# A change to a kernel

A Trainium2 kernel in raw Bass. Each change is traced through the code before it is run; then its result is given, and at the end why.

## The inputs

From the reference program:

~~~python
D_MODEL = 1024
BATCH = 1
SEQ = 128
DEPTH = 1
DEC_BATCH = 1
DEC_SEQ = 1024
PAST_LEN = 128
GRID_W = 64
D_MIX = D_MODEL
D_POOL = D_MIX // 2
D_LRU = D_MIX - D_POOL
D_IN = D_POOL + 2 * D_LRU
POOL_WINDOWS = (2, 4, 8, 16)
N_POOL_GROUPS = len(POOL_WINDOWS)
POOL_GROUP_W = D_POOL // N_POOL_GROUPS
N_LRU_HEADS = 8
LRU_HEAD_DIM = D_LRU // N_LRU_HEADS
CONV_W = 4
CONV_LEFT = CONV_W // 2
LRU_C = 8.0
N_EXPERTS = 16
EC_FACTOR = 2
D_EXPERT = 1024
N_MOD = 6
EPS = 1e-6
kernel_name = "hybrid_pool_rglru_ec_diffusion_step"
_drawn_inputs = setup_inputs
def setup_inputs(seed: int = 0) -> dict:
    key = jax.random.key(seed)
    ks = jax.random.split(key, 32)
    f32 = jnp.float32
    nrm = lambda k, shape, s: jax.random.normal(k, shape, f32) * s
    u = jax.random.uniform(ks[20], (DEPTH, 2, D_LRU), f32, 0.9, 0.999)
    sig = u ** (1.0 / LRU_C)
    lam = jnp.log(sig) - jnp.log1p(-sig)
    return {
        'x_prompt': nrm(ks[0], (BATCH, SEQ, D_MODEL), 1.0),
        'x_sample': nrm(ks[1], (DEC_BATCH, DEC_SEQ, D_MODEL), 1.0),
        'state_rglru': nrm(ks[2], (DEC_BATCH, DEPTH, 2, D_LRU), 0.5),
        'c': nrm(ks[3], (DEC_BATCH, D_MODEL), 1.0),
        'c_ctx': nrm(ks[4], (D_MODEL,), 1.0),
        'w_mod': nrm(ks[5], (DEPTH, D_MODEL, N_MOD * D_MODEL), 0.5 * D_MODEL ** -0.5),
        'b_mod': nrm(ks[6], (DEPTH, N_MOD * D_MODEL), 0.01),
        'g_norm_mix': 1.0 + nrm(ks[7], (DEPTH, D_MODEL), 0.02),
        'g_norm_ffn': 1.0 + nrm(ks[8], (DEPTH, D_MODEL), 0.02),
        'w_in': nrm(ks[9], (DEPTH, D_MODEL, D_IN), D_MODEL ** -0.5),
        'w_pool': nrm(ks[10], (DEPTH, N_POOL_GROUPS, POOL_GROUP_W, POOL_GROUP_W), POOL_GROUP_W ** -0.5),
        'pool_scale': 0.5 + nrm(ks[11], (DEPTH, D_POOL), 0.1),
        'w_conv': nrm(ks[12], (DEPTH, CONV_W, D_LRU), CONV_W ** -0.5),
        'b_conv': nrm(ks[13], (DEPTH, D_LRU), 0.01),
        'w_gate_a': nrm(ks[14], (DEPTH, 2, N_LRU_HEADS, LRU_HEAD_DIM, LRU_HEAD_DIM), LRU_HEAD_DIM ** -0.5),
        'b_gate_a': nrm(ks[15], (DEPTH, 2, N_LRU_HEADS, LRU_HEAD_DIM), 0.01),
        'w_gate_x': nrm(ks[16], (DEPTH, 2, N_LRU_HEADS, LRU_HEAD_DIM, LRU_HEAD_DIM), LRU_HEAD_DIM ** -0.5),
        'b_gate_x': nrm(ks[17], (DEPTH, 2, N_LRU_HEADS, LRU_HEAD_DIM), 0.01),
        'lru_lambda': lam,
        'w_out': nrm(ks[18], (DEPTH, D_MIX, D_MODEL), D_MIX ** -0.5),
        'w_router': nrm(ks[19], (DEPTH, D_MODEL, N_EXPERTS), D_MODEL ** -0.5),
        'w_exp_gate': nrm(ks[21], (DEPTH, N_EXPERTS, D_MODEL, D_EXPERT), D_MODEL ** -0.5),
        'w_exp_up': nrm(ks[22], (DEPTH, N_EXPERTS, D_MODEL, D_EXPERT), D_MODEL ** -0.5),
        'w_exp_down': nrm(ks[23], (DEPTH, N_EXPERTS, D_EXPERT, D_MODEL), D_EXPERT ** -0.5),
        'g_final': 1.0 + nrm(ks[24], (D_MODEL,), 0.02),
    }
def setup_inputs(seed=0):
    import zlib
    import numpy as np
    out = dict(_drawn_inputs(seed))
    spreads = {}
    factors = {'state_rglru': 2.879,
     'g_norm_mix': 5.114,
     'g_norm_ffn': 8.0,
     'pool_scale': 2.851,
     'b_gate_a': 8.0,
     'b_gate_x': 8.0,
     'g_final': 2.857}
    for name, (base, spread) in spreads.items():
        noise = np.random.default_rng([zlib.crc32(name.encode()), seed]).standard_normal(out[name].shape)
        drawn = base * np.exp(spread * noise) if base else spread * noise
        out[name] = __import__('jax').numpy.asarray(drawn.astype(out[name].dtype))
    for name, factor in factors.items():
        out[name] = (out[name] * factor).astype(out[name].dtype)
    return out
~~~

## The kernel

This version passes the check below. Parts that the changes do not touch are left out, as marked.

~~~python
from contextlib import ExitStack
import numpy as np
import concourse.bass as bass
from concourse import mybir
D = 1024
P = 128
KC = D // P
N_LAT, N_CTX = 1024, 128
T = N_LAT + N_CTX
NT = T // P
CTX_TILE = NT - 1
SEG = T // 3
GRID_W, GRID_H = 64, N_LAT // 64
PAD = 8
PW = GRID_W + 2 * PAD
PH = GRID_H + 2 * PAD
NG = 4
LC = 4
CONV_W = 4
NE, CAP_L, CAP_C = 16, 128, 16
CAP = CAP_L + CAP_C
EPS = 1e-6
UW = 256
UN = KC * UW
RAW = 6
TILES_A = 4
SPLIT = 4
UPE = 12
ROWS = {}
_at = 0
for _name, _n in (("b_mod", 48), ("g_mix", 8), ("g_ffn", 8), ("c", 8), ("c_ctx", 8), ("pool_scale", 4),
                  ("w_conv", 16), ("b_conv", 4), ("b_gate_a", 8), ("b_gate_x", 8), ("lam", 8)):
    ROWS[_name] = (_at, _at + _n)
    _at += _n
assert _at == P
SHIFT1, SCALE1, GATE1, SHIFT2, SCALE2, GATE2 = (8 * i for i in range(6))
NMOD1, NMOD2 = 8, 16
def hybrid_step_kernel(nc, x_prompt, x_sample, state_rglru, c, c_ctx, w_mod, b_mod, g_norm_mix, g_norm_ffn,
                       w_in, w_pool, pool_scale, w_conv, b_conv, w_gate_a, b_gate_a, w_gate_x, b_gate_x,
                       lru_lambda, w_out, w_router, w_exp_gate, w_exp_up, w_exp_down, g_final,
                       identity, inv_count, y_prompt, y_sample, new_state):
    f32, f32r, u32 = mybir.dt.float32, mybir.dt.float32r, mybir.dt.uint32
    ACT = mybir.ActivationFunctionType
    ALU = mybir.AluOpType
    AX = mybir.AxisListType
# ... lines 46 to 53 left out
    JOB = {j: n for n, j in enumerate(j for j in order if j[0] != "M")}
    NJOBS = len(JOB)
    POOL_ORDER = (3, 2, 1, 0)
    IN_CHUNK = {"P": 0, "L": 4, "E": 8}
    units = [("mod", u) for u in range(NMOD1)]
    for j in order:
        if j[0] == "M":
            units.append(("mod", NMOD1 + j[1]))
        elif j[0] in IN_CHUNK:
            u = ("in", (IN_CHUNK[j[0]] + j[1]) // 2)
            if u not in units:
                units.append(u)
    units += [("out", u) for u in range(D // UW)]
    UNIT = {u: n for n, u in enumerate(units)}
    OUT0 = UNIT[("out", 0)]
    MOE0 = len(units)
    def slot(n):
        return n % RAW
    def loads(n):
        return 16 * (n // RAW + 1)
    h_rows = nc.dram_tensor("h_rows", [T, D], f32).ap()
    y_rows = nc.dram_tensor("y_rows", [T, D], f32).ap()
    ctx = ExitStack()
    phase1, phase2, moe = ExitStack(), ExitStack(), ExitStack()
    def sb(name, shape, dt=f32, stack=ctx):
        return stack.enter_context(nc.sbuf_tensor(name, shape, dt))
    def sem(name):
        return ctx.enter_context(nc.semaphore(name))
    with ctx:
        ps = ctx.enter_context(nc.psum_tensor("ps", [P, 8, 512], f32))
# ... lines 84 to 106 left out
        probs = sb("probs", [P, NT, NE])
        g_lat, i_lat = sb("g_lat", [CAP_L, NE]), sb("i_lat", [CAP_L, NE], u32)
        g_ctx, i_ctx = sb("g_ctx", [CAP_C, NE]), sb("i_ctx", [CAP_C, NE], u32)
        last_ctx = sb("last_ctx", [CAP_C, 1], u32)
        gi_lat, gi_ctx = sb("gi_lat", [CAP_L, 1], u32), sb("gi_ctx", [CAP_C, 1], u32)
        si_lat, si_ctx = sb("si_lat", [CAP_L, 1], u32), sb("si_ctx", [CAP_C, 1], u32)
        sg_lat, sg_ctx = sb("sg_lat", [CAP_L, 1]), sb("sg_ctx", [CAP_C, 1])
        with ExitStack() as over:
            y_lo = sb("y_lo", [P, KC, T], f32r, stack=over)
# ... lines 116 to 129 left out
        UL, UC = 2, N_LAT + 5
# ... lines 131 to 139 left out
        NI = GRID_W + GRID_H + N_CTX
# ... lines 141 to 154 left out
        aff_w = [sb(f"aff_w{i}", [NE, max(TILES_A * P, N_LAT - TILES_A * P)], stack=phase2) for i in range(2)]
        top_a, top_ai, top_af = sb("top_a", [NE, CAP_L], stack=phase2), sb("top_ai", [NE, CAP_L], u32, stack=phase2), sb("top_af", [NE, CAP_L], stack=phase2)
        top_b, top_bi = sb("top_b", [NE, CAP_L], stack=phase2), sb("top_bi", [NE, CAP_L], u32, stack=phase2)
        rev_b, rev_bf = sb("rev_b", [NE, CAP_L], stack=phase2), sb("rev_bf", [NE, CAP_L], stack=phase2)
        pair, pair_d = sb("pair", [CAP_L, 4, NE], stack=phase2), sb("pair_d", [CAP_L, 2, NE], stack=phase2)
        top_c, top_ci, top_cf = sb("top_c", [NE, CAP_C], stack=phase2), sb("top_ci", [NE, CAP_C], u32, stack=phase2), sb("top_cf", [NE, CAP_C], stack=phase2)
        phase2.close()
        phase1.close()
        split = sb("split", [P, SPLIT, 2, KC, UW], f32r, stack=moe)
        sb("g2_kept", [P, 2 * D], stack=moe)
        x_l = sb("x_l", [CAP_L, D], stack=moe)
        x_c = sb("x_c", [CAP_C, D], stack=moe)
        xt = sb("xt", [P, KC, 2, CAP], f32r, stack=moe)
        gate_f = sb("gate_f", [P, 2, 2, CAP], stack=moe)
        gate_s = sb("gate_s", [P, 2, 2, CAP], stack=moe)
        up_f = sb("up_f", [P, 2, CAP], stack=moe)
        hid_f = sb("hid_f", [P, 2, 2, CAP], stack=moe)
        hid = sb("hid", [P, KC, 2, CAP], f32r, stack=moe)
        down = sb("down", [P, KC, CAP], stack=moe)
        o_l = sb("o_l", [CAP_L, D], stack=moe)
        o_c = sb("o_c", [CAP_C, D], stack=moe)
        junk2 = sb("junk2", [P, D], stack=moe)
        g_fin = sb("g_fin", [P, D], stack=moe)
# ... lines 178 to 189 left out
        lam_act, lam_dve, rate_ready = sem("lam_act"), sem("lam_dve"), sem("rate_ready")
        pads_ready, up_ready, conv_done = sem("pads_ready"), sem("up_ready"), sem("conv_done")
        decay_ready, scan_done, gelu_used = sem("decay_ready"), sem("scan_done"), sem("gelu_used")
        box_ready, pooled = sem("box_ready"), sem("pooled")
        diag_ready, rows_spread, rows_kept = sem("diag_ready"), sem("rows_spread"), sem("rows_kept")
        state_turned, state_kept, state_stored = sem("state_turned"), sem("state_kept"), sem("state_stored")
        act_step, dve_step, pool_step = sem("act_step"), sem("dve_step"), sem("pool_step")
        w_out_hi, w_out_lo, y_out_hi, y_out_lo = (sem("w_out_hi"), sem("w_out_lo"), sem("y_out_hi"), sem("y_out_lo"))
        mix_done, mix_read, x1_ready = sem("mix_done"), sem("mix_read"), sem("x1_ready")
        sq2_ready, rstd2_ready, xn2_ready, hn2_ready = sem("sq2_ready"), sem("rstd2_ready"), sem("xn2_ready"), sem("hn2_ready")
        h_stored = [sem(f"h_stored_{i}") for i in range(2)]
        y_stored = [sem(f"y_stored_{i}") for i in range(2)]
        hn2_turned, hn2_t_ready, logits_done = sem("hn2_turned"), sem("hn2_t_ready"), sem("logits_done")
        max_ready, exp_ready, probs_ready = sem("max_ready"), sem("exp_ready"), sem("probs_ready")
        probs_turned, aff_ready = sem("probs_turned"), sem("aff_ready")
        top_ready, top_turned, routed = sem("top_ready"), sem("top_turned"), sem("routed")
        gi_ready, gathered, x_turned, xt_hi, xt_lo = (sem("gather_index_ready"), sem("gathered"), sem("x_turned"),
                                                      sem("xt_hi"), sem("xt_lo"))
        hi_done, lo_done, unit_done = sem("hi_done"), sem("lo_done"), sem("unit_done")
        psum_read, silu_done, mul_done = sem("psum_read"), sem("silu_done"), sem("mul_done")
        hid_hi, hid_lo = sem("hid_hi"), sem("hid_lo")
        rows_turned, out_scaled, scattered = sem("rows_turned"), sem("out_scaled"), sem("scattered")
        si_ready, ctx_scaled = sem("scatter_index_ready"), sem("ctx_scaled")
        paused = sem("paused")
        y_loaded = [sem(f"y_loaded_{t}") for t in range(NT)]
        g_fin_loaded = sem("g_fin_loaded")
        rows_back, sum_ready = sem("rows_back"), sem("sum_ready")
        sq4_ready, rstd4_ready, last_ready, last_stored = (sem("sq4_ready"), sem("rstd4_ready"), sem("last_ready"),
                                                           sem("last_stored"))
        sq3_ready, rstd3_ready, end_ready, stored = sem("sq3_ready"), sem("rstd3_ready"), sem("end_ready"), sem("stored")
        SMALL = 16 * 11
        END_STEP = 8
        def tile(s):
            return slice(TILES[s] * P, (TILES[s] + 1) * P)
        LAG = 3
        def vec(name):
            a, b = ROWS[name]
            return vecs[:, a:b]
        def stream(t):
            return 1 if t == CTX_TILE else 0
        def unit_source(kind, u):
            w = {"mod": w_mod, "in": w_in, "out": w_out}[kind]
            return w[0, :, u * UW:(u + 1) * UW].rearrange("(k p) n -> p k n", p=P)
        def x_tile(t):
            return x_prompt[0, :, :] if t == CTX_TILE else x_sample[0, t * P:(t + 1) * P, :]
        def y_end(t):
            a = t % 2 * (KC // 2)
            return raw[:, slot(MOE0 + (UPE - RAW) + t // 2), a:a + KC // 2, :].rearrange("p k n -> p (k n)")
        def out_tile(t):
            return y_prompt[0, :, :] if t == CTX_TILE else y_sample[0, t * P:(t + 1) * P, :]
        TILES = list(range(NT - 1)) + [CTX_TILE]
# ... lines 241 to 245 left out
        EARLY_ROWS = ("c", "c_ctx", "g_mix", "g_ffn", "pool_scale")
        block = ctx.enter_context(nc.Block())
        @block.sync
        def _(sp):
            def wait_used(n):
                kind, u = units[n]
                if kind == "mod" and u < NMOD1:
                    sp.wait_ge(mods_done, u + 1)
                elif kind == "mod":
                    sp.wait_ge(part_ready, u - NMOD1 + 1)
                else:
                    sp.wait_ge(job_done, 1 + max(JOB[(x, k)] for x, a in IN_CHUNK.items() for k in range(4)
                                                 if (a + k) // 2 == u))
            def load_unit(n):
                kind, u = units[n]
                if n >= RAW:
                    wait_used(n - RAW)
                sp.dma_start(raw[:, slot(n), :, :], unit_source(kind, u)).then_inc(loaded[slot(n)], 16)
            for name, (a, b) in ROWS.items():
                if name not in EARLY_ROWS:
                    sp.dma_start(rows_in[a:b, :], sources[name].rearrange("(r n) -> r n", n=P)).then_inc(rows_loaded, 16)
            for n in range(MOE0):
                load_unit(n)
            def load_residual(s):
                if s >= 2:
                    sp.wait_ge(x1_ready, s - 1)
                else:
                    sp.wait_ge(scan_done, 2 * LC)
                    sp.wait_ge(job_read, NJOBS)
                    sp.wait_ge(gelu_used, LC)
                    sp.wait_ge(pooled, NG)
                sp.dma_start(x_res[:, s % 2, :], x_tile(TILES[s])).then_inc(res_loaded[s % 2], 16)
            EXPERTS = {"g": w_exp_gate, "u": w_exp_up, "d": w_exp_down}
            def load_expert(e, j):
                kind, k = ("gu"[j % 2], j // 2) if j < 8 else ("d", j - 8)
                first = not isinstance(e, int)
                w = EXPERTS[kind]
                src = w[0, bass.ds(e, 1), :, k * UW:(k + 1) * UW] if first else w[0, e:e + 1, :, k * UW:(k + 1) * UW]
                sp.dma_start(raw[:, slot(MOE0 + j), :, :], src.rearrange("o (k p) n -> p (o k) n", p=P))\
                  .then_inc(loaded[slot(MOE0 + j)], 16)
            for s in range(NT):
                load_residual(s)
            for j in range(UPE):
                if j < RAW:
                    sp.wait_ge(mix_done, NT)
# ... lines 291 to 293 left out
            with sp.Fori(1, NE) as e:
                for j in range(UPE):
                    sp.wait_ge(lo_done, e * UPE + (j - RAW + 1))
                    load_expert(e, j)
            sp.dma_start(g_fin[:, :], g_final.partition_broadcast(P)).then_inc(g_fin_loaded, 16)
            sp.wait_ge(scattered, 32 * (NE - 1))
            for t in range(NT + 4):
                if t < NT:
                    if t % 2 == 0:
                        sp.wait_ge(lo_done, (NE - 1) * UPE + (UPE - RAW) + t // 2 + 1)
                    sp.dma_start(y_end(t), y_rows[t * P:(t + 1) * P, :]).then_inc(y_loaded[t], 16)
                if t >= 4:
# ... lines 306 to 311 left out
        def _(act):
            steps = [0]
            def link(ins):
                ins.then_inc(act_step, 1)
                steps[0] += 1
                act.wait_ge(act_step, steps[0])
# ... lines 318 to 336 left out
            def bank_parts(j, dst):
                for n in range(3):
                    yield ps[:, 3 * (j % 2) + n, 0:SEG], dst[:, n * SEG:(n + 1) * SEG]
            for job in order:
# ... lines 341 to 344 left out
                if kind == "x":
# ... lines 346 to 348 left out
                    for n, (a, b, s) in enumerate(((0, 512, 0), (512, N_LAT, 0), (N_LAT, T, 1))):
                        last_i = act.activation(h_t[:, k, a:b], ps[:, 3 * (j % 2) + n, 0:b - a], ACT.Identity,
                                                scale=scale_a[:, k, s:s + 1], bias=mod[:, SHIFT1 + k, s:s + 1])
                    last_i.then_inc(job_read, 1)
                elif kind == "L":
                    if k == 0:
# ... lines 355 to 358 left out
                    b = 3 * (j % 2)
                    act.activation(up[:, UL:UL + SEG], ps[:, b, 0:SEG], ACT.Copy)
                    act.activation(up[:, UL + SEG:UL + 2 * SEG], ps[:, b + 1, 0:SEG], ACT.Copy)
                    act.activation(up[:, UL + 2 * SEG:UL + N_LAT], ps[:, b + 2, 0:N_LAT - 2 * SEG], ACT.Copy)
                    act.activation(up[:, UC:UC + N_CTX], ps[:, b + 2, N_LAT - 2 * SEG:SEG], ACT.Copy).then_inc(job_read, 1)
                elif kind == "P":
                    q = POOL_ORDER.index(k)
# ... lines 366 to 369 left out
                    for n in range(3):
                        rows = (SEG if n < 2 else N_LAT - 2 * SEG) // GRID_W
                        at = n * SEG // GRID_W
                        act.activation(pad_l[:, q % 2, at:at + rows, PAD:PAD + GRID_W],
                                       ps[:, 3 * (j % 2) + n, 0:rows * GRID_W].rearrange("p (r w) -> p r w", w=GRID_W),
                                       ACT.Copy)
                    act.activation(pad_c[:, q % 2, PAD:PAD + N_CTX], ps[:, 3 * (j % 2) + 2, N_LAT - 2 * SEG:SEG],
                                   ACT.Copy).then_inc(job_read, 1)
                elif kind == "E":
                    if k > 0:
# ... lines 380 to 383 left out
                    for src, dst in bank_parts(j, gelu):
                        last_i = act.activation(dst, src, ACT.Gelu_apprx_tanh)
                    last_i.then_inc(job_read, 1)
                elif kind == "G":
                    _, k, r, ax = job
                    d = 2 * k + r
                    m = r * LC + k
                    if ax == 0:
# ... lines 392 to 394 left out
                        for src, dst in bank_parts(j, r_a):
                            last_i = act.activation(dst, src, ACT.Sigmoid, bias=vec("b_gate_a")[:, m:m + 1])
                        last_i.then_inc(job_read, 1)
                    else:
                        act.wait_ge(job_done, j + 1)
                        for src, dst in bank_parts(j, i_b):
                            last_i = act.activation(dst, src, ACT.Sigmoid, bias=vec("b_gate_x")[:, m:m + 1])
                        last_i.then_inc(job_read, 1)
                        act.wait_ge(rate_ready, 1)
                        act.wait_ge(job_read, JOB[("G", k, r, 0)] + 1)
# ... lines 405 to 407 left out
                elif kind == "O":
                    act.wait_ge(job_done, j + 1)
                    for src, dst in bank_parts(j, y_t[:, k, :]):
                        last_i = act.activation(dst, src, ACT.Copy, scale=vec("pool_scale")[:, k:k + 1])
                    last_i.then_inc(job_read, 1)
            for q in range(16):
                v, s, h = q // 4, q // 2 % 2, q % 2
                dst = bc[:, v, s, :] if v < 3 else g2[:, s, :]
                act.wait_ge(rows_spread, q + 1)
                act.activation(dst[:, 512 * h:512 * h + 512], ps[:, 6 + q % 2, :], ACT.Copy).then_inc(rows_kept, 1)
                if q % 4 == 1:
                    u = q // 4
# ... lines 420 to 424 left out
                    act.wait_ge(loaded[slot(OUT0 + u)], loads(OUT0 + u))
                    act.activation(w_hi[:, u, :, :], raw[:, slot(OUT0 + u), :, :], ACT.Copy).then_inc(w_out_hi, 1)
            def mixer_high(s):
                if s >= 2:
                    act.wait_ge(mix_done, s - 1)
                act.activation(y_hi[:, s % 2, :, 0:P], y_t[:, :, tile(s)], ACT.Copy).then_inc(y_out_hi, 1)
            act.wait_ge(gelu_used, LC)
            act.wait_ge(part_ready, NMOD2)
            mixer_high(0)
            mixer_high(1)
            for s in range(NT + 1):
# ... lines 436 to 447 left out
                if s < NT:
                    act.wait_ge(rstd2_ready, s + 1)
                    act.activation(hn2[:, s % 2, :], x1[:, s % 2, :], ACT.Copy, scale=rstd[:, 1, s:s + 1])\
                       .then_inc(xn2_ready, 1)
                    if s + 2 < NT:
# ... lines 453 to 456 left out
                    for h in range(2):
                        last_i = act.activation(hn2_t[:, s % 2, 4 * h:4 * h + 4, :],
                                                ps[:, 4 + h, :].rearrange("p (k n) -> p k n", k=4), ACT.Copy)
                    last_i.then_inc(hn2_t_ready, 1)
            def split_high(e, j):
                m = e * UPE + j
                load_base = e * (16 * UPE // RAW)
                act.wait_ge(loaded[slot(MOE0 + j)], load_base + loads(MOE0 + j))
                if not (isinstance(e, int) and e == 0 and j < SPLIT):
                    act.wait_ge(unit_done, m + (1 - SPLIT))
                act.activation(split[:, j % SPLIT, 0, :, :], raw[:, slot(MOE0 + j), :, :], ACT.Copy).then_inc(hi_done, 1)
            def hidden_high(e, k):
                act.wait_ge(mul_done, e * 4 + (k + 1))
                if not (isinstance(e, int) and e == 0):
                    act.wait_ge(unit_done, e * UPE)
                act.activation(hid[:, 2 * k:2 * k + 2, 0, :], hid_f[:, k % 2, :, :], ACT.Copy).then_inc(hid_hi, 1)
            def after_product(e, j):
                if j < 8 and j % 2 == 0:
                    k = j // 2
                    act.wait_ge(psum_read, e * UPE + (j + 1))
                    if not (isinstance(e, int) and e == 0 and k < 2):
                        act.wait_ge(mul_done, e * 4 + (k - 1))
                    act.activation(gate_s[:, k % 2, :, :], gate_f[:, k % 2, :, :], ACT.Silu).then_inc(silu_done, 1)
                    if k > 0:
                        hidden_high(e, k - 1)
                elif j == 7:
                    hidden_high(e, 3)
            def input_high(e):
                act.wait_ge(x_turned, e + 1)
                for h in range(2):
                    act.activation(xt[:, 4 * h:4 * h + 4, 0, 0:CAP_L], ps[:, 6 + h, :].rearrange("p (k n) -> p k n", k=4),
                                   ACT.Copy)
                act.activation(xt[:, :, 0, CAP_L:CAP], ps[:, 0, 0:KC * CAP_C].rearrange("p (k n) -> p k n", k=KC),
                               ACT.Copy).then_inc(xt_hi, 1)
            def expert(e, is_first, is_last):
                for j in range(UPE):
                    if not (is_first and j < LAG):
                        split_high(e, j)
                    if j >= LAG:
                        after_product(e, j - LAG)
                    if j == 7 + LAG and not is_last:
                        input_high(e + 1)
                    if is_last and j >= END_STEP:
                        last_norm(j - END_STEP)
            def last_norm(t):
                act.wait_ge(y_loaded[t], 16)
                if t > 0:
                    act.wait_ge(sq3_ready, t)
                act.activation(junk2[:, :], y_end(t), ACT.Square, accum_out=sumsq[:, 2, t:t + 1]).then_inc(sq3_ready, 1)
            act.wait_ge(hn2_ready, NT)
            act.wait_ge(mix_done, NT)
            for j in range(LAG):
                split_high(0, j)
            input_high(0)
# ... lines 511 to 513 left out
            expert(NE - 1, False, True)
            for t in range(UPE - END_STEP, NT):
                last_norm(t)
            act.wait_ge(sq3_ready, NT)
# ... lines 518 to 520 left out
            act.wait_ge(sq4_ready, 1)
            act.activation(junk2[0:CAP_C, :], x_c[:, :], ACT.Square, accum_out=sumsq[0:CAP_C, 3, 1:2]).then_inc(sq4_ready, 1)
        @block.gpsimd
        def _(pool):
            steps = [0]
            def link(ins):
                ins.then_inc(pool_step, 1)
                steps[0] += 1
                pool.wait_ge(pool_step, steps[0])
# ... lines 530 to 532 left out
            def root(norm, t, ready, done, n=P):
                pool.wait_ge(ready, t + 1)
                x = rstd[0:n, norm, t:t + 1]
                link(pool.tensor_scalar(x, sumsq[0:n, norm, t:t + 1], 1.0 / D, EPS, ALU.mult, ALU.add))
                pool.tensor_tensor(x, x, half[0:n, :], ALU.pow).then_inc(done, 1)
# ... lines 538 to 556 left out
            def doubling(g, first, middle, final, take, size):
                spans, a, b = [], 0, size
                for s in range(g, -1, -1):
                    spans.insert(0, (a, b))
                    h = max(1, 2 ** (s - 1))
                    a, b = a - h, b + h
                src = first
                for s, (a, b) in enumerate(spans):
                    left, right = (1, 0) if s == 0 else (2 ** (s - 1), 2 ** (s - 1))
                    dst = final if s == g else take(middle[s % 2], a, b)
                    link(pool.tensor_tensor(dst, take(src, a - left, b - left), take(src, a + right, b + right), ALU.add))
                    src = middle[s % 2]
            def along_row(buf, a, b):
                return buf[:, :, PAD + a:PAD + b]
            def along_column(buf, a, b):
                return buf[:, PAD + a:PAD + b, :]
            def along_line(buf, a, b):
                return buf[:, PAD + a:PAD + b]
# ... lines 575 to 599 left out
            def pause(before):
                if not (isinstance(before, int) and before == 0):
                    pool.wait_ge(paused, before)
                pool.tensor_tensor(spare[:, 1:2], spare[:, 0:1], spare[:, 0:1], ALU.add).then_inc(paused, 1)
            def gather(e, paused_before):
                if not (isinstance(e, int) and e == 0):
                    pool.wait_ge(x_turned, e)
                pool.wait_ge(gi_ready, e + 1)
                pause(paused_before)
                pool.indirect_dma_start(x_l[:, :], None, h_rows, bass.IndirectOffsetOnAxis(ap=gi_lat[:, :], axis=0))\
                    .then_inc(gathered, 16)
                pool.indirect_dma_start(x_c[:, :], None, h_rows, bass.IndirectOffsetOnAxis(ap=gi_ctx[:, :], axis=0))\
                    .then_inc(gathered, 16)
            def scatter(e, paused_before):
                pool.wait_ge(out_scaled, e + 1)
                pause(paused_before)
                pool.indirect_dma_start(y_rows, bass.IndirectOffsetOnAxis(ap=si_lat[:, :], axis=0), o_l[:, :], None,
                                        compute_op=ALU.add).then_inc(scattered, 16)
                pool.indirect_dma_start(y_rows, bass.IndirectOffsetOnAxis(ap=si_ctx[:, :], axis=0), o_c[:, :], None,
                                        compute_op=ALU.add).then_inc(scattered, 16)
                pool.wait_ge(scattered, e * 32 + 32)
# ... lines 621 to 628 left out
            pool.indirect_dma_start(x_l[:, :], None, y_rows, bass.IndirectOffsetOnAxis(ap=gi_lat[:, :], axis=0))\
                .then_inc(rows_back, 16)
            pool.indirect_dma_start(x_c[:, :], None, y_rows, bass.IndirectOffsetOnAxis(ap=gi_ctx[:, :], axis=0))\
                .then_inc(rows_back, 16)
            for t in range(NT):
                root(2, t, sq3_ready, rstd3_ready)
            root(3, 0, sq4_ready, rstd4_ready)
            root(3, 1, sq4_ready, rstd4_ready, CAP_C)
            pool.wait_ge(stored, 16 * NT)
            pool.wait_ge(last_ready, 1)
# ... lines 639 to 642 left out
            pause(2 * NE + 1)
            pool.indirect_dma_start(y_prompt[0], bass.IndirectOffsetOnAxis(ap=last_ctx[:, :], axis=0), x_c[:, :], None)\
                .then_inc(last_stored, 16)
        @block.vector
        def _(dve):
            steps = [0]
            def link(ins):
                ins.then_inc(dve_step, 1)
                steps[0] += 1
                dve.wait_ge(dve_step, steps[0])
# ... lines 653 to 675 left out
            def add_bias(a, b):
                v = vecs[:, a:b].unsqueeze(2).broadcast_to([P, b - a, 2])
                link(dve.tensor_tensor(mod[:, a:b, :], ps[:, 6, 2 * a:2 * b].rearrange("p (k s) -> p k s", s=2), v, ALU.add))
            def one_plus_scale(a, g):
                return dve.scalar_tensor_tensor(out=scale_a[:, :, :], in0=mod[:, a:a + KC, :], scalar=1.0,
                                                in1=vec(g).unsqueeze(2).broadcast_to([P, KC, 2]),
                                                op0=ALU.add, op1=ALU.mult)
# ... lines 683 to 688 left out
            SEQS = ((UL, 0, N_LAT), (UC, N_LAT, N_CTX))
# ... lines 690 to 718 left out
                    def run(x):
                        x = x[:, a:b]
                        return x if r == 0 else x[:, ::-1]
# ... lines 722 to 730 left out
            def pooling(g):
# ... lines 732 to 742 left out
                link(dve.tensor_tensor(dc, box_c[g % 2][:, PAD:PAD + N_CTX], inv[:, g, GRID_W + GRID_H:NI], ALU.mult))
                dve.tensor_tensor(dc, dc, pad_c[:, q % 2, PAD:PAD + N_CTX], ALU.subtract).then_inc(pooled, 1)
            def gated(k):
                dve.wait_ge(job_read, JOB[("E", k)] + 1)
                dve.tensor_tensor(y_t[:, LC + k, :], y_t[:, LC + k, :], gelu[:, 0:T], ALU.mult).then_inc(gelu_used, 1)
# ... lines 748 to 809 left out
            def out_weight_low(u):
                dve.wait_ge(w_out_hi, u + 1)
                dve.tensor_tensor(w_lo[:, u, :, :], raw[:, slot(OUT0 + u), :, :], w_hi[:, u, :, :].bitcast(f32),
                                  ALU.subtract).then_inc(w_out_lo, 1)
            def mixer_low(s):
                dve.wait_ge(y_out_hi, s + 1)
                dve.tensor_tensor(y_lo[:, :, tile(s)], y_t[:, :, tile(s)], y_hi[:, s % 2, :, 0:P].bitcast(f32), ALU.subtract)\
                   .then_inc(y_out_lo, 1)
            dve.wait_ge(mods_done, NMOD1 + NMOD2)
# ... lines 819 to 838 left out
            def top_round(aff, work, best, index, n, rounds):
                src = aff if n == 0 else work[(n - 1) % 2]
                link(dve.max(best[:, 8 * n:8 * n + 8], src))
                ins = dve.max_index(index[:, 8 * n:8 * n + 8], best[:, 8 * n:8 * n + 8], src)
                if n < rounds - 1:
                    link(dve.match_replace(work[n % 2], best[:, 8 * n:8 * n + 8], src, -1.0))
                else:
                    link(ins)
            ROUNDS = CAP_L // 8
            done = [0]
            def rounds(n):
                for m in range(done[0], min(done[0] + n, 2 * ROUNDS)):
                    if m < ROUNDS:
                        top_round(aff_a[:, :], [w[:, 0:TILES_A * P] for w in aff_w], top_a, top_ai, m, ROUNDS)
                    else:
                        top_round(aff_b[:, :], [w[:, 0:N_LAT - TILES_A * P] for w in aff_w], top_b, top_bi, m - ROUNDS, ROUNDS)
                    done[0] += 1
            def softmax_max(t):
                dve.wait_ge(logits_done, t + 1)
                dve.tensor_reduce(logit_max[:, t:t + 1], ps[:, 6, 0:NE], AX.X, ALU.max, negate=True).then_inc(max_ready, 1)
            def softmax_rows(t):
                dve.wait_ge(exp_ready, t + 1)
                link(dve.reciprocal(prob_inv[:, t:t + 1], prob_sum[:, t:t + 1]))
                dve.tensor_scalar(probs[:, t, :], probs[:, t, :], prob_inv[:, t:t + 1], None, ALU.mult)\
                   .then_inc(probs_ready, 1)
            def affinities(t):
                dve.wait_ge(probs_turned, t + 1)
                a = TILES[t] * P
                dst = (aff_c[:, :] if TILES[t] == CTX_TILE else aff_a[:, a:a + P] if TILES[t] < TILES_A else
                       aff_b[:, a - TILES_A * P:a - TILES_A * P + P])
                dve.tensor_copy(dst, ps[0:NE, 7, 0:P]).then_inc(aff_ready, 1)
                dve.wait_ge(aff_ready, t + 1)
# ... lines 871 to 900 left out
            rounds(2 * ROUNDS)
            for n in range(CAP_C // 8):
                top_round(aff_c[:, :], [w[:, 0:N_CTX] for w in aff_w], top_c, top_ci, n, CAP_C // 8)
            dve.tensor_copy(top_af[:, :], top_ai[:, :]).then_inc(top_ready, 1)
            dve.tensor_copy(rev_b[:, :], top_b[:, ::-1]).then_inc(top_ready, 1)
# ... lines 906 to 912 left out
            dve.tensor_tensor(pair_d[:, 0, :], pair[:, 0, :], pair[:, 2, :], ALU.is_ge).then_inc(dve_step, 1)
            dve.tensor_tensor(pair_d[:, 1, :], pair[:, 1, :], pair[:, 3, :], ALU.subtract).then_inc(dve_step, 1)
            steps[0] += 2
            dve.wait_ge(dve_step, steps[0])
            link(dve.tensor_tensor(pair_d[:, 0, :], pair_d[:, 0, :], pair_d[:, 1, :], ALU.mult))
            link(dve.tensor_tensor(pair_d[:, 0, :], pair_d[:, 0, :], pair[:, 3, :], ALU.add))
            dve.tensor_copy(i_lat[:, :], pair_d[:, 0, :]).then_inc(routed, 1)
            dve.tensor_copy(g_ctx[:, :], ps[0:CAP_C, 5, 0:NE]).then_inc(routed, 1)
            dve.tensor_copy(i_ctx[:, :], ps[0:CAP_C, 5, NE:2 * NE]).then_inc(routed, 1)
            dve.tensor_scalar(last_ctx[:, :], ps[0:CAP_C, 5, 2 * NE - 1:2 * NE], -float(N_LAT), None, ALU.add)\
               .then_inc(routed, 1)
            dve.wait_ge(routed, 5)
            def column(x, e):
                return x[:, e:e + 1] if isinstance(e, int) else x[:, bass.ds(e, 1)]
            def gather_index(e):
                dve.wait_ge(routed, 5)
                dve.tensor_copy(gi_lat[:, :], column(i_lat, e))
                dve.tensor_copy(gi_ctx[:, :], column(i_ctx, e)).then_inc(gi_ready, 1)
            def split_low(e, j):
                dve.wait_ge(hi_done, e * UPE + (j + 1))
                dve.tensor_tensor(split[:, j % SPLIT, 1, :, :], raw[:, slot(MOE0 + j), :, :],
                                  split[:, j % SPLIT, 0, :, :].bitcast(f32), ALU.subtract).then_inc(lo_done, 1)
            def hidden_low(e, k):
                dve.wait_ge(hid_hi, e * 4 + (k + 1))
                dve.tensor_tensor(hid[:, 2 * k:2 * k + 2, 1, :], hid_f[:, k % 2, :, :],
                                  hid[:, 2 * k:2 * k + 2, 0, :].bitcast(f32), ALU.subtract).then_inc(hid_lo, 1)
            def after_product(e, j):
                if j < 8 and j % 2 and not (isinstance(e, int) and e == 0 and j == 1):
                    dve.wait_ge(mul_done, e * 4 + j // 2)
                dve.wait_ge(unit_done, e * UPE + (j + 1))
                k = j // 2 if j < 8 else j - 8
                dst = down[:, 2 * k:2 * k + 2, :] if j >= 8 else up_f[:, :, :] if j % 2 else gate_f[:, k % 2, :, :]
                b = 2 * (j % 3)
                dve.tensor_reduce(dst, ps[:, b:b + 2, 0:2 * CAP].rearrange("p c (h n) -> p c n h", h=2), AX.X, ALU.add)\
                   .then_inc(psum_read, 1)
                if j < 8 and j % 2:
                    if k > 0:
                        hidden_low(e, k - 1)
                    dve.wait_ge(silu_done, e * 4 + (k + 1))
                    dve.wait_ge(psum_read, e * UPE + (j + 1))
                    dve.tensor_tensor(hid_f[:, k % 2, :, :], up_f[:, :, :], gate_s[:, k % 2, :, :], ALU.mult)\
                       .then_inc(mul_done, 1)
                    if k == 3:
                        hidden_low(e, 3)
            def input_low(e):
                dve.wait_ge(xt_hi, e + 1)
                for h in range(2):
                    dve.tensor_tensor(xt[:, 4 * h:4 * h + 4, 1, 0:CAP_L], ps[:, 6 + h, :].rearrange("p (k n) -> p k n", k=4),
                                      xt[:, 4 * h:4 * h + 4, 0, 0:CAP_L].bitcast(f32), ALU.subtract)
                dve.tensor_tensor(xt[:, :, 1, CAP_L:CAP], ps[:, 0, 0:KC * CAP_C].rearrange("p (k n) -> p k n", k=KC),
                                  xt[:, :, 0, CAP_L:CAP].bitcast(f32), ALU.subtract).then_inc(xt_lo, 1)
            def scatter_index(e):
                dve.wait_ge(routed, 5)
                dve.tensor_copy(si_lat[:, :], column(i_lat, e))
                dve.tensor_copy(si_ctx[:, :], column(i_ctx, e))
                dve.tensor_copy(sg_lat[:, :], column(g_lat, e))
                dve.tensor_copy(sg_ctx[:, :], column(g_ctx, e)).then_inc(si_ready, 1)
            def scale_rows(e):
                dve.wait_ge(si_ready, e + 1)
                dve.wait_ge(rows_turned, e + 1)
                for h in range(2):
                    a, b = 512 * h, 512 * h + 512
                    ins = dve.scalar_tensor_tensor(out=o_c[:, a:b], in0=ps[0:CAP_C, 4 + h, :], scalar=sg_ctx[:, 0:1],
                                                   in1=g2[0:CAP_C, 1, a:b], op0=ALU.mult, op1=ALU.mult)
                ins.then_inc(ctx_scaled, 1)
                for h in range(2):
                    a, b = 512 * h, 512 * h + 512
                    ins = dve.scalar_tensor_tensor(out=o_l[:, a:b], in0=ps[:, 6 + h, :], scalar=sg_lat[:, 0:1],
                                                   in1=g2[:, 0, a:b], op0=ALU.mult, op1=ALU.mult)
                ins.then_inc(out_scaled, 1)
            def expert(e, is_first, is_last):
                for j in range(UPE):
                    if j == 1 and not is_last:
                        gather_index(e + 1)
                    if j == 1 and not is_first:
                        scatter_index(e - 1)
                    if j == UPE - 1 and not is_first:
                        dve.wait_ge(scattered, e * 32)
                    if j >= LAG:
                        after_product(e, j - LAG)
                    elif not is_first:
                        after_product(e - 1, j - LAG + UPE)
                    if not (is_first and j < LAG):
                        split_low(e, j)
                    if j == LAG and not is_first:
                        scale_rows(e - 1)
                    if j == 7 + LAG and not is_last:
                        input_low(e + 1)
                    if is_last and j >= END_STEP + 1:
                        last_norm(j - END_STEP - 1)
            def last_norm(t):
                dve.wait_ge(g_fin_loaded, 16)
                dve.wait_ge(rstd3_ready, t + 1)
                dve.scalar_tensor_tensor(out=y_end(t), in0=y_end(t), scalar=rstd[:, 2, t:t + 1], in1=g_fin[:, :],
                                         op0=ALU.mult, op1=ALU.mult).then_inc(end_ready, 1)
            gather_index(0)
            for j in range(LAG):
                split_low(0, j)
            input_low(0)
            expert(0, True, False)
            with dve.Fori(1, NE - 1) as e:
                expert(e, False, False)
            expert(NE - 1, False, True)
            for j in range(UPE - LAG, UPE):
                after_product(NE - 1, j)
                for t in range(2 * j - 15, min(2 * j - 13, NT - 1)):
                    last_norm(t)
            scatter_index(NE - 1)
            scale_rows(NE - 1)
            last_norm(NT - 1)
            dve.wait_ge(rows_back, 32)
            dve.wait_ge(out_scaled, NE)
            dve.tensor_tensor(x_l[:, :], x_l[:, :], o_l[:, :], ALU.add).then_inc(sum_ready, 1)
            dve.tensor_tensor(x_c[:, :], x_c[:, :], o_c[:, :], ALU.add).then_inc(sum_ready, 1)
            dve.wait_ge(sum_ready, 2)
            dve.wait_ge(rstd4_ready, 1)
            dve.scalar_tensor_tensor(out=x_l[:, :], in0=x_l[:, :], scalar=rstd[:, 3, 0:1], in1=g_fin[:, :],
                                     op0=ALU.mult, op1=ALU.mult).then_inc(last_ready, 1)
            dve.wait_ge(rstd4_ready, 2)
            dve.scalar_tensor_tensor(out=x_c[:, :], in0=x_c[:, :], scalar=rstd[0:CAP_C, 3, 1:2], in1=g_fin[0:CAP_C, :],
                                     op0=ALU.mult, op1=ALU.mult).then_inc(last_ready, 1)
        @block.tensor
        def _(pe):
# ... lines 1036 to 1051 left out
            def modulate(u):
                pe.wait_ge(part_ready, u + 1)
                for i in range(2):
                    for s in range(2):
                        col = 2 * (2 * (NMOD1 + u) + i) + s
                        ins = pe.matmul(ps[:, 6, col:col + 1], part[:, u % 2, s, i * P:(i + 1) * P], ones[:, 0:1],
                                        start=True, stop=True)
                ins.then_inc(mods_done, 1)
# ... lines 1060 to 1119 left out
            def out_product(s, half, chunks):
                for k in chunks:
                    hi, lo = y_hi[:, s % 2, k, 0:P], y_lo[:, k, tile(s)]
                    for n, (y, w) in enumerate(((hi, w_hi), (hi, w_lo), (lo, w_hi))):
                        ins = pe.matmul(ps[:, 2 * (s % 2) + half, :].rearrange("p (u n) -> p u n", u=2), y,
                                        w[:, 2 * half:2 * half + 2, k, :],
                                        start=(k == 0 and n == 0), stop=(k == KC - 1 and n == 2))
                if half == 1 and chunks[-1] == KC - 1:
                    ins.then_inc(mix_done, 1)
# ... lines 1129 to 1154 left out
                if s < NT:
                    out_product(s, 1, range(KC - 2, KC))
                if 0 <= s - 1 < NT:
                    t = s - 1
                    pe.wait_ge(hn2_t_ready, t + 1)
                    if t >= 1:
                        pe.wait_ge(exp_ready, t)
                    for k in range(KC):
                        ins = pe.matmul(ps[:, 6, 0:NE], hn2_t[:, t % 2, k, :], w_r[:, k, :],
                                        start=(k == 0), stop=(k == KC - 1))
                    ins.then_inc(logits_done, 1)
            pe.wait_ge(top_ready, 4)
            for n, best in enumerate((top_a, top_af, rev_b, rev_bf)):
                pe.transpose(ps[:, 4, n * NE:(n + 1) * NE], best[:, :], ident[0:NE, 0:NE]).then_inc(top_turned, 1)
            for n, best in enumerate((top_c, top_cf)):
                pe.transpose(ps[0:CAP_C, 5, n * NE:(n + 1) * NE], best[:, :], ident[0:NE, 0:NE]).then_inc(top_turned, 1)
            def turn_input(e):
                pe.wait_ge(gathered, e * 32 + 32)
                if not (isinstance(e, int) and e == 0):
                    pe.wait_ge(psum_read, e * UPE - 5)
                    if not (isinstance(e, int) and e == 1):
                        pe.wait_ge(out_scaled, e - 1)
                for k in range(KC):
                    pe.transpose(ps[:, 6 + k // 4, (k % 4) * P:(k % 4 + 1) * P], x_l[:, k * P:(k + 1) * P], ident[:, :])
                for k in range(KC):
                    ins = pe.transpose(ps[:, 0, k * CAP_C:(k + 1) * CAP_C], x_c[:, k * P:(k + 1) * P],
                                       ident[0:CAP_C, 0:CAP_C])
                ins.then_inc(x_turned, 1)
            def turn_rows(e):
                pe.wait_ge(psum_read, e * UPE + UPE)
                if isinstance(e, int) and e == NE - 1:
                    pe.wait_ge(out_scaled, e)
                else:
                    pe.wait_ge(xt_lo, e + 2)
                for k in range(KC):
                    pe.transpose(ps[:, 6 + k // 4, (k % 4) * P:(k % 4 + 1) * P], down[:, k, 0:CAP_L], ident[:, :])
                for k in range(KC):
                    ins = pe.transpose(ps[0:CAP_C, 4 + k // 4, (k % 4) * P:(k % 4 + 1) * P], down[:, k, CAP_L:CAP],
                                       ident[:, :])
                ins.then_inc(rows_turned, 1)
            def product(e, j, is_last):
                pe.wait_ge(lo_done, e * UPE + (j + 1))
                some = not (isinstance(e, int) and e == 0)
                if some or j >= 3:
                    pe.wait_ge(psum_read, e * UPE + (j - 2))
                if j == 0:
                    pe.wait_ge(xt_lo, e + 1)
                if j == 2 and some:
                    pe.wait_ge(ctx_scaled, e)
                if j == 8:
                    pe.wait_ge(hid_lo, e * 4 + 3)
                if j == 9 and not is_last:
                    pe.wait_ge(xt_lo, e + 2)
                src = xt if j < 8 else hid
                for i in range(2):
                    out = ps[:, 2 * (j % 3) + i, :]
                    for c in range(KC):
                        if j == 8 and i == 0 and c == KC - 2:
                            pe.wait_ge(hid_lo, e * 4 + 4)
                        pe.matmul(out[:, 0:2 * CAP], split[:, j % SPLIT, 0, c, i * P:(i + 1) * P],
                                  src[:, c, :, :].rearrange("p h n -> p (h n)"), start=(c == 0), stop=False)
                        ins = pe.matmul(out[:, 0:CAP], split[:, j % SPLIT, 1, c, i * P:(i + 1) * P], src[:, c, 0, :],
                                        start=False, stop=(c == KC - 1))
                ins.then_inc(unit_done, 1)
            def expert(e, is_first, is_last):
                for j in range(UPE):
                    product(e, j, is_last)
                    if j == 0 and not is_first:
                        turn_rows(e - 1)
                    if j == 7 and not is_last:
                        turn_input(e + 1)
            pe.wait_ge(routed, 5)
# ... lines 1227 to 1232 left out
_INS = ["x_prompt", "x_sample", "state_rglru", "c", "c_ctx", "w_mod", "b_mod", "g_norm_mix", "g_norm_ffn", "w_in",
        "w_pool", "pool_scale", "w_conv", "b_conv", "w_gate_a", "b_gate_a", "w_gate_x", "b_gate_x", "lru_lambda",
        "w_out", "w_router", "w_exp_gate", "w_exp_up", "w_exp_down", "g_final"]
_OUTS = [((1, N_CTX, D), "float32"), ((1, N_LAT, D), "float32"), ((1, 1, 2, LC * P), "float32")]
def window_counts():
    out = np.zeros((NG, GRID_W + GRID_H + N_CTX), np.float32)
    for g in range(NG):
        w, at = 2 ** (g + 1), 0
        for n in (GRID_W, GRID_H, N_CTX):
            t = np.arange(n)
            count = np.minimum(t + w - w // 2, n) - np.maximum(t - w // 2, 0)
            out[g, at:at + n] = 1.0 / count
            at += n
    return out
def kernel(**inputs):
# ... lines 1248 to 1253 left out
    for name in _INS + list(consts):
        a = np.ascontiguousarray(inputs[name] if name in inputs else consts[name])
        arrays[f"in_{name}_dram"] = a
        args.append(nc.dram_tensor(f"in_{name}_dram", a.shape, _mybir.dt.from_np(a.dtype), kind="ExternalInput").ap())
    for i, (shape, dtype) in enumerate(_OUTS):
        args.append(nc.dram_tensor(f"out_{i}_dram", shape, _mybir.dt.from_np(np.dtype(dtype)),
# ... lines 1260 to 1264 left out
~~~

## The check

Each version is built for the chip and then run in the instruction-level simulator with its race detector on. The run must end, and the outputs must be finite and agree with the reference within bounds. A version can fail by a data race, a semaphore race, a deadlock, NaN or inf, wrong values, a read of memory that it has not written, or a refusal by the build. The simulator fills memory that was never written with NaN and refuses most reads of bytes that still belong to an earlier tile. The race detector takes semaphore waits and drains, with what follows from them, as order. Queue order serves between TensorE's matmuls and transposes, except in the row-tile case below; on another engine it does not order a compute instruction's write after an earlier compute instruction's read, whatever the distance. It also counts as data races, when nothing orders them, two engines on one PSUM bank and 32-partition quadrant, reads included; two matmuls from different row tiles of one tiling mode into one bank and quadrant; and two Pool instructions in which different Q7 cores both read or both write the same 16 partitions, the cores being counted from each operand's start partition. A wait on an engine's compute instruction covers its earlier compute instructions. Most reads of SBUF or PSUM bytes last written under another tensor's name are refused, padding included.

## Change 1, to the kernel above

~~~diff
--- before.py
+++ after.py
@@ -24,6 +24,7 @@
 UN = KC * UW
 RAW = 6
 TILES_A = 4
+BANK = 512
 SPLIT = 4
 UPE = 12
 ROWS = {}
@@ -486,7 +487,7 @@
                 for h in range(2):
                     act.activation(xt[:, 4 * h:4 * h + 4, 0, 0:CAP_L], ps[:, 6 + h, :].rearrange("p (k n) -> p k n", k=4),
                                    ACT.Copy)
-                act.activation(xt[:, :, 0, CAP_L:CAP], ps[:, 0, 0:KC * CAP_C].rearrange("p (k n) -> p k n", k=KC),
+                act.activation(xt[:, :, 0, CAP_L:CAP], ps[:, 0, BANK - KC * CAP_C:BANK].rearrange("p (k n) -> p k n", k=KC),
                                ACT.Copy).then_inc(xt_hi, 1)
             def expert(e, is_first, is_last):
                 for j in range(UPE):
@@ -937,17 +938,17 @@
                 dve.tensor_tensor(hid[:, 2 * k:2 * k + 2, 1, :], hid_f[:, k % 2, :, :],
                                   hid[:, 2 * k:2 * k + 2, 0, :].bitcast(f32), ALU.subtract).then_inc(hid_lo, 1)
             def after_product(e, j):
+                if j < 8 and j % 2 and j > 1:
+                    hidden_low(e, j // 2 - 1)
                 if j < 8 and j % 2 and not (isinstance(e, int) and e == 0 and j == 1):
                     dve.wait_ge(mul_done, e * 4 + j // 2)
-                dve.wait_ge(unit_done, e * UPE + (j + 1))
                 k = j // 2 if j < 8 else j - 8
                 dst = down[:, 2 * k:2 * k + 2, :] if j >= 8 else up_f[:, :, :] if j % 2 else gate_f[:, k % 2, :, :]
                 b = 2 * (j % 3)
+                dve.wait_ge(unit_done, e * UPE + (j + 1))
                 dve.tensor_reduce(dst, ps[:, b:b + 2, 0:2 * CAP].rearrange("p c (h n) -> p c n h", h=2), AX.X, ALU.add)\
                    .then_inc(psum_read, 1)
                 if j < 8 and j % 2:
-                    if k > 0:
-                        hidden_low(e, k - 1)
                     dve.wait_ge(silu_done, e * 4 + (k + 1))
                     dve.wait_ge(psum_read, e * UPE + (j + 1))
                     dve.tensor_tensor(hid_f[:, k % 2, :, :], up_f[:, :, :], gate_s[:, k % 2, :, :], ALU.mult)\
@@ -959,7 +960,7 @@
                 for h in range(2):
                     dve.tensor_tensor(xt[:, 4 * h:4 * h + 4, 1, 0:CAP_L], ps[:, 6 + h, :].rearrange("p (k n) -> p k n", k=4),
                                       xt[:, 4 * h:4 * h + 4, 0, 0:CAP_L].bitcast(f32), ALU.subtract)
-                dve.tensor_tensor(xt[:, :, 1, CAP_L:CAP], ps[:, 0, 0:KC * CAP_C].rearrange("p (k n) -> p k n", k=KC),
+                dve.tensor_tensor(xt[:, :, 1, CAP_L:CAP], ps[:, 0, BANK - KC * CAP_C:BANK].rearrange("p (k n) -> p k n", k=KC),
                                   xt[:, :, 0, CAP_L:CAP].bitcast(f32), ALU.subtract).then_inc(xt_lo, 1)
             def scatter_index(e):
                 dve.wait_ge(routed, 5)
@@ -1170,14 +1171,12 @@
                 pe.transpose(ps[0:CAP_C, 5, n * NE:(n + 1) * NE], best[:, :], ident[0:NE, 0:NE]).then_inc(top_turned, 1)
             def turn_input(e):
                 pe.wait_ge(gathered, e * 32 + 32)
-                if not (isinstance(e, int) and e == 0):
-                    pe.wait_ge(psum_read, e * UPE - 5)
-                    if not (isinstance(e, int) and e == 1):
-                        pe.wait_ge(out_scaled, e - 1)
+                if not (isinstance(e, int) and e <= 1):
+                    pe.wait_ge(out_scaled, e - 1)
                 for k in range(KC):
                     pe.transpose(ps[:, 6 + k // 4, (k % 4) * P:(k % 4 + 1) * P], x_l[:, k * P:(k + 1) * P], ident[:, :])
                 for k in range(KC):
-                    ins = pe.transpose(ps[:, 0, k * CAP_C:(k + 1) * CAP_C], x_c[:, k * P:(k + 1) * P],
+                    ins = pe.transpose(ps[:, 0, BANK - (KC - k) * CAP_C:BANK - (KC - k - 1) * CAP_C], x_c[:, k * P:(k + 1) * P],
                                        ident[0:CAP_C, 0:CAP_C])
                 ins.then_inc(x_turned, 1)
             def turn_rows(e):
@@ -1203,8 +1202,6 @@
                     pe.wait_ge(ctx_scaled, e)
                 if j == 8:
                     pe.wait_ge(hid_lo, e * 4 + 3)
-                if j == 9 and not is_last:
-                    pe.wait_ge(xt_lo, e + 2)
                 src = xt if j < 8 else hid
                 for i in range(2):
                     out = ps[:, 2 * (j % 3) + i, :]
~~~

### Trace

1. The diff, hunk by hunk.
   - `BANK = 512` is added, the fp32 width of a PSUM bank.
   - `input_high`: the ACT read of bank 0 moves from columns 0:128 to 384:512.
   - `after_product` on DVE: `hidden_low(e, k-1)` moves ahead of the `mul_done` and `unit_done` waits and the reduce. The `unit_done` wait moves to just before the reduce.
   - `input_low`: the DVE read of bank 0 moves to 384:512.
   - `turn_input`: the wait `psum_read >= e*UPE - 5` goes. The `out_scaled` wait is kept for e > 1. The `x_c` transposes write bank 0 columns 384:512.
   - `product`: the wait `xt_lo >= e + 2` at j == 9 goes.

2. The constant and the new columns. KC*CAP_C is 8*16 = 128, so BANK - 128 = 384. Transpose k writes from 512 - (8-k)*16: k=0 gives 384:400, k=7 gives 496:512. Each is 16 wide, as `x_c` transposed requires: CAP_C rows become 16 columns on 128 partitions. Both readers take 384:512 split as (k n) with n=16. The layout matches, and it stays inside one bank.

3. Does product overwrite those columns? `out[:, 0:2 * CAP]` is columns 0:288 of bank 2*(j%3)+i. 288 is below 384, so the bytes are disjoint. The data themselves no longer collide between bank 0 products (j = 0, 3, 6, 9) and the turned rows. The has_written bits do share the bank. At the transposes, product 6 has been issued in full, and the next bank 0 group, j=9, opens with `start=(c == 0)`. TensorE instructions keep issue order, so no open group loses its bits.

4. The hidden_low move: can it deadlock? Take e=0, DVE after_product(0,3), run at DVE trip j=6. `hidden_low(0, 0)` waits hid_hi >= 1. ACT raises that in after_product(0,2) at ACT trip j=5, through `hidden_high(e, 0)`. That needs mul_done >= 1 (DVE after_product(1), trip 4) and psum_read >= 3 (DVE after_product(2), trip 5). Before it, ACT's split_high(5) needs unit_done >= 2, product 1, whose low part was made long before. Nothing needs DVE trip 6. For j=7, k=3: hid_hi >= 3 comes from ACT after_product(6), needing psum_read >= 7 and mul_done >= 3, both made by earlier DVE trips. No cycle arises.

5. Do buffers survive that move? `hid_f[:, k % 2]` is rewritten at `mul` k after hidden_low(k-2) read it. Between the two stand the waits `mul_done` e*4+k and `psum_read` e*UPE+(j+1), on later DVE instructions, and a wait on an engine's compute instruction covers its earlier compute instructions. ACT's hidden_high(k-2) read is covered by hidden_low's hid_hi wait. `up_f` still has the `mul_done` wait ahead of the reduce. The reduce still has `unit_done` directly in front. This part holds.

6. The removed `psum_read` wait: what orders the transposes of `turn_input(1)` after DVE's reduce of product 6? In expert(0), PE issues product 7, then turn_input(1). The old wait was psum_read >= 12 - 5 = 7, which is exactly the reduce of product 6, `ps[:, 0:2, 0:2*CAP]`, banks 0 and 1. The new code has only `gathered >= 64`, since e <= 1 skips out_scaled. PE's last psum_read wait is at product 7: 0 + (7 - 2) = 5, which covers the reduce of product 4. Product 6 waited for 4.

7. Could another wait imply psum_read >= 7? Product 7 waits lo_done >= 8, i.e. split_low(0,7), DVE trip 7. In that trip after_product(0,4) runs first, which is reduce 4. Reduce 6 is in DVE trip 9, two trips later. `gathered` comes from Pool's gather(1), which waits x_turned >= 1, `gi_ready >= 2` and `paused`. gather_index(1) is issued at DVE trip 1. The partly printed Pool loop shows scatter tied only to out_scaled, which for expert 0 rises in expert 1. So nothing printed orders the transposes after reduce 6.

8. Does that count with disjoint columns? The transposes write bank 0, columns 384:512, 128 partitions. The reduce reads bank 0, columns 0:288, 128 partitions. The Trainium skill's PSUM page states that TensorE writing and VectorE reading the same bank and quadrant collide even at different addresses, and that the guard is by bank and quadrant. The check counts that as a data race too. PE may reach the transposes immediately after product 7, while reduce 6 needs unit_done >= 7 and may run alongside.

9. A middle trip, e=5: turn_input(6) waits out_scaled >= 5, scale_rows(4), run at DVE trip 3 of expert 5. That precedes reduce 6 (trip 9) by six trips. The same hole is there.

10. The removed `xt_lo` wait at j == 9: product(0,9) writes banks 0 and 1. It waits lo_done >= 10 (DVE trip 9) and psum_read >= 7. Readers of bank 0 columns 384:512 are ACT input_high(1), at ACT trip 10 after split_high(10), and DVE input_low(1), at DVE trip 10 after split_low(10). Both come after the events product 9 waits for, so neither is ordered before it. Product 9 is thus unordered with an ACT read and a DVE read of bank 0: a second bank conflict of the same kind. Product 10 uses banks 2 and 3. Product 12, next expert's j=0, does wait xt_lo, but too late to help.

11. Banks 6 and 7 of turn_input: previous users are scale_rows, covered by out_scaled for e > 1, and for e = 1 the only earlier reader is input_low(0), before product 0 by `xt_lo >= 1`. `turn_rows` still waits xt_lo e+2. These stand.

12. Weighing. Moving the columns removes the byte overlap but not the bank overlap, and both waits that kept the engines apart by bank are gone. The first met is turn_input(1)'s transposes into bank 0 against DVE's reduce of product 6 in expert 0; next is product 9 against input_high and input_low. Both lack order on every schedule. The values might well come out right where timing is kind, but the detector goes by order. The forecast is a data race through a PSUM bank conflict.

Verdict before the run: it fails with a data race (chance of passing: 3 in 100).

### Result

The version failed with a data race.

~~~text
PsumBankConflict: PSUM bank conflict (core 0): PE WRITE(ps) and the earlier DVE READ(ps) both use PSUM bank 0, partitions 0-31, and nothing orders them: the earlier instruction is DVE instruction #644 and engine PE is only synchronized with DVE instructions through #639.
Prior Instruction I-2649 : DVE TensorReduce wait:S[unit_done]>=7 out=[dt.float32@gate_f_set+288:[[576, 128], [1, 288]]] in=[dt.float32@ps_set:[[4096, 128], [512, 2], [1, 144], [144, 2]]] op=AluOpType.add axis=AxisListType.X  update:S[psum_read]++1
Current Instruction I-4688 :  PE Matmult out=[dt.float32@ps_set+384:[[4096, 128], [1, 16]]] in=[dt.float32@ident_set:[[128, 16], [1, 16]], dt.float32@x_c_set:[[1024, 16], [1, 128]]] start_tensor_calc=True stop_tensor_calc=True is_transpose=True tile_size=(32, 128) tile_position=(0, 0) 
~~~

## Why change 1 failed

Another version passed the same check. Against the failing version (the hunks that bear on the fault; 3 others are left out):

~~~diff
--- before.py
+++ after.py
@@ -484,11 +484,12 @@
                     hidden_high(e, 3)
             def input_high(e):
                 act.wait_ge(x_turned, e + 1)
+                act.activation(xt[:, :, 0, CAP_L:CAP], ps[:, 0, 0:KC * CAP_C].rearrange("p (k n) -> p k n", k=KC),
+                               ACT.Copy).then_inc(xt_c_hi, 1)
                 for h in range(2):
-                    act.activation(xt[:, 4 * h:4 * h + 4, 0, 0:CAP_L], ps[:, 6 + h, :].rearrange("p (k n) -> p k n", k=4),
-                                   ACT.Copy)
-                act.activation(xt[:, :, 0, CAP_L:CAP], ps[:, 0, BANK - KC * CAP_C:BANK].rearrange("p (k n) -> p k n", k=KC),
-                               ACT.Copy).then_inc(xt_hi, 1)
+                    last_i = act.activation(xt[:, 4 * h:4 * h + 4, 0, 0:CAP_L],
+                                            ps[:, 6 + h, :].rearrange("p (k n) -> p k n", k=4), ACT.Copy)
+                last_i.then_inc(xt_hi, 1)
             def expert(e, is_first, is_last):
                 for j in range(UPE):
                     if not (is_first and j < LAG):
@@ -955,13 +956,17 @@
                        .then_inc(mul_done, 1)
                     if k == 3:
                         hidden_low(e, 3)
+            def input_c_low(e):
+                dve.wait_ge(xt_c_hi, e + 1)
+                dve.tensor_tensor(xt[:, :, 1, CAP_L:CAP], ps[:, 0, 0:KC * CAP_C].rearrange("p (k n) -> p k n", k=KC),
+                                  xt[:, :, 0, CAP_L:CAP].bitcast(f32), ALU.subtract).then_inc(xt_c_lo, 1)
             def input_low(e):
                 dve.wait_ge(xt_hi, e + 1)
                 for h in range(2):
-                    dve.tensor_tensor(xt[:, 4 * h:4 * h + 4, 1, 0:CAP_L], ps[:, 6 + h, :].rearrange("p (k n) -> p k n", k=4),
-                                      xt[:, 4 * h:4 * h + 4, 0, 0:CAP_L].bitcast(f32), ALU.subtract)
-                dve.tensor_tensor(xt[:, :, 1, CAP_L:CAP], ps[:, 0, BANK - KC * CAP_C:BANK].rearrange("p (k n) -> p k n", k=KC),
-                                  xt[:, :, 0, CAP_L:CAP].bitcast(f32), ALU.subtract).then_inc(xt_lo, 1)
+                    ins = dve.tensor_tensor(xt[:, 4 * h:4 * h + 4, 1, 0:CAP_L],
+                                            ps[:, 6 + h, :].rearrange("p (k n) -> p k n", k=4),
+                                            xt[:, 4 * h:4 * h + 4, 0, 0:CAP_L].bitcast(f32), ALU.subtract)
+                ins.then_inc(xt_lo, 1)
             def scatter_index(e):
                 dve.wait_ge(routed, 5)
                 dve.tensor_copy(si_lat[:, :], column(i_lat, e))
@@ -993,6 +998,8 @@
                         after_product(e, j - LAG)
                     elif not is_first:
                         after_product(e - 1, j - LAG + UPE)
+                    if j == 7 + LAG and not is_last:
+                        input_c_low(e + 1)
                     if not (is_first and j < LAG):
                         split_low(e, j)
                     if j == LAG and not is_first:
@@ -1171,12 +1179,14 @@
                 pe.transpose(ps[0:CAP_C, 5, n * NE:(n + 1) * NE], best[:, :], ident[0:NE, 0:NE]).then_inc(top_turned, 1)
             def turn_input(e):
                 pe.wait_ge(gathered, e * 32 + 32)
-                if not (isinstance(e, int) and e <= 1):
-                    pe.wait_ge(out_scaled, e - 1)
+                if not (isinstance(e, int) and e == 0):
+                    pe.wait_ge(psum_read, e * UPE - 5)
+                    if not (isinstance(e, int) and e == 1):
+                        pe.wait_ge(out_scaled, e - 1)
                 for k in range(KC):
                     pe.transpose(ps[:, 6 + k // 4, (k % 4) * P:(k % 4 + 1) * P], x_l[:, k * P:(k + 1) * P], ident[:, :])
                 for k in range(KC):
-                    ins = pe.transpose(ps[:, 0, BANK - (KC - k) * CAP_C:BANK - (KC - k - 1) * CAP_C], x_c[:, k * P:(k + 1) * P],
+                    ins = pe.transpose(ps[:, 0, k * CAP_C:(k + 1) * CAP_C], x_c[:, k * P:(k + 1) * P],
                                        ident[0:CAP_C, 0:CAP_C])
                 ins.then_inc(x_turned, 1)
             def turn_rows(e):
@@ -1202,6 +1212,8 @@
                     pe.wait_ge(ctx_scaled, e)
                 if j == 8:
                     pe.wait_ge(hid_lo, e * 4 + 3)
+                if j == 9 and not is_last:
+                    pe.wait_ge(xt_c_lo, e + 2)
                 src = xt if j < 8 else hid
                 for i in range(2):
                     out = ps[:, 2 * (j % 3) + i, :]
~~~

The message pairs DVE's reduce on `unit_done >= 7`, which is product 6 of expert 0 (output `gate_f` offset 288, the k % 2 = 1 half), with a TensorE transpose of `x_c` into `ps` column 384. Both touch bank 0. The cause is the removal from `turn_input` of `pe.wait_ge(psum_read, e * UPE - 5)`, 7 for e = 1.

What remains on PE reaches less far: product 7 waits `psum_read` 5 and `lo_done` 8. The latter is `split_low(0, 7)`, likely #639. `hidden_low(0, 1)`, reduce 5, the multiply and `split_low(0, 8)` follow, so reduce 6 falls on #644, as printed.

Moving the columns to 384:512 clears product's 0:288 bytes but not the bank. The deciding rule, from the check and the PSUM page, is that bank and quadrant count, not address.

The repair restores the `psum_read` wait and the first columns, a real order. It also gives product 9 a wait on `xt_c_lo`, raised by `input_c_low` after ACT's bank 0 read. The original kernel was protected by that same `psum_read` wait and by `xt_lo` at j == 9.

A chip would be harmed if the accesses overlap: the page measured PSUM_COLLISION and wrong reads even at disjoint columns. On a chip: not run.

The trace in hindsight. Steps 6 to 8 decided it: waits reaching 5 and `lo_done` 8, against a reduce two DVE trips later.

Step 7, "scatter tied only to out_scaled", is false: `scatter` also calls `pause`, which waits `paused`. The "partly printed Pool loop" there is left out; only the functions `pause`, `gather` and `scatter` are printed. The #639 in the message settles that doubt.

Step 11, "the only earlier reader is input_low(0)", is false: `input_high(0)` on ACT also reads banks 6 and 7, covered through `xt_hi` and then `xt_lo`.

Step 10's second fault agrees with the code, though product 8's `hid_lo` 4 also precedes product 9; that too comes before `input_low`. It is not run in the failing version; the passing one lacks it, by `xt_c_lo`.

To carry over. When a PSUM region is moved to free columns of a bank that another engine still reads, keep the waits that separate the engines by bank and quadrant. Before deleting such a wait, trace how far the remaining semaphore waits reach on the other engine.
